# A change to a kernel

A Trainium2 kernel in raw Bass. Each change is traced through the code before it is run; then its result is given, and at the end why.

## The inputs

From the reference program:

~~~python
D_MODEL = 1024
BATCH = 1
SEQ = 512
DEPTH = 2
HEAD_DIM = 64
GRID_W = 64
BLOCK = 128
NA_HEADS = 8
NA_ROW_K = 8
NA_COL_K = 16
SW_Q_HEADS = 8
SW_KV_HEADS = 2
SW_WINDOW = 128
DIFF_HEADS = 4
N_BRANCH = 3
BRANCH_W = 512
D_FF = 2816
ROPE_THETA = 10000.0
EPS = 1e-6
NEG = -1e30
A_W = NA_HEADS * HEAD_DIM
B_QW = SW_Q_HEADS * HEAD_DIM
B_KVW = SW_KV_HEADS * HEAD_DIM
C_QKW = 2 * DIFF_HEADS * HEAD_DIM
C_VW = DIFF_HEADS * 2 * HEAD_DIM
SPLIT_SIZES = (A_W, A_W, A_W, B_QW, B_KVW, B_KVW, C_QKW, C_QKW, C_VW, N_BRANCH * D_MODEL)
IN_COLS = sum(SPLIT_SIZES)
DEPTH_2 = 1
N_META = 16
NEG_INF = -1e30
SWA_WINDOW = 128
SWA_Q_HEADS = 8
SWA_KV_HEADS = 2
SWA_GROUP = SWA_Q_HEADS // SWA_KV_HEADS
FOX_HEADS = 8
LRU_WIDTH = D_MODEL // 2
LRU_BLOCKS = 8
LRU_BLOCK_DIM = LRU_WIDTH // LRU_BLOCKS
CONV_WIDTH = 4
LRU_C = 8.0
REL_BUCKETS = 32
REL_MAX_DIST = 128
D_FF_2 = ((-(-8 * D_MODEL // 3)) + 255) // 256 * 256
IN_COLS_2 = sum(SPLIT_SIZES_2)
_drawn_inputs = setup_inputs
def setup_inputs(seed=0):
    out = dict(first_inputs(seed))
    for name, value in second_inputs(seed + 1).items():
        if name != "x":
            out[name + "_2"] = value
    return out
def setup_inputs(seed=0):
    import zlib
    import numpy as np
    out = dict(_drawn_inputs(seed))
    spreads = {}
    factors = {'sw_sink': 8.0,
     'rel_bias_table_2': 3.363,
     'norm_mix_2': 4.657,
     'swa_sinks_2': 200.0,
     'conv_b_2': 3.486,
     'lru_b_r_2': 32.579,
     'lru_b_i_2': 8.0,
     'norm_ffn_2': 7.299}
    for name, (base, spread) in spreads.items():
        noise = np.random.default_rng([zlib.crc32(name.encode()), seed]).standard_normal(out[name].shape)
        drawn = base * np.exp(spread * noise) if base else spread * noise
        out[name] = __import__('jax').numpy.asarray(drawn.astype(out[name].dtype))
    for name, factor in factors.items():
        out[name] = (out[name] * factor).astype(out[name].dtype)
    return out
~~~

## The kernel

This version passes the check below. Parts that the changes do not touch are left out, as marked.

~~~python
import math
from contextlib import ExitStack
import numpy as np
import concourse.bass as bass
from concourse import mybir
F32 = mybir.dt.float32
F32R = mybir.dt.float32r
ALU = mybir.AluOpType
ACT = mybir.ActivationFunctionType
AX = mybir.AxisListType
MUL, ADD, SUB, MAX, MIN = ALU.mult, ALU.add, ALU.subtract, ALU.max, ALU.min
P = 128
D = 1024
KT = 8
# ... lines 15 to 57 left out
def pack(x):
# ... lines 59 to 81 left out
    brs.append(np.stack([tiles_t(b[0][PAIRED]), tiles_t(b[1]), tiles_t(b[2])]))
# ... lines 83 to 111 left out
    for t, (q0, k0) in enumerate(((0, 0), (16, 8), (48, 32))):
        q, k = np.arange(P)[:, None], np.arange(2 * P)[None, :]
        qc, kc = q0 + q % 16, k0 + k % 32
        dr, dc = k // 32 - q // 16 + 7, kc - qc + 15
        start = np.clip(qc - 8, 0, 48)
        np.copyto(out["rpb"][..., 256 * t:256 * t + 256], x["na_rpb"][:, :, dr, np.clip(dc, 0, 30)],
                  where=(kc >= start) & (kc < start + 16))
    lw = np.zeros((2, 4, P, P), f)
    for i, name in enumerate(("lru_w_r_2", "lru_w_i_2")):
# ... lines 121 to 164 left out
class Job:
    def __init__(self, at, tag, first, pieces, kt, banks, chunks):
        self.at, self.tag, self.first, self.pieces = at, tag, first, pieces
        self.kt, self.banks, self.chunks = kt, banks, chunks
        self.kind = tag[0]
        self.last = first + len(pieces) - 1
# ... lines 171 to 177 stand in the diff
            self.now.append(done)
            cum += q
            first = done
# ... lines 181 to 187 stand in the diff
    return {0: 0, 2: 1, 3: 2, 5: 3, 7: 4}.get(v)
def layer_of(v):
    return {0: 0, 1: 0, 2: 0, 3: 1, 4: 1, 5: 1, 6: 2, 7: 2}[v]
PRE = [("f1pre", 0), ("mpre", 0), ("f2pre", 0), ("f1pre", 1), ("mpre", 1), ("f2pre", 1), ("mpre", 2), ("fpre", 2)]
POST = [("f1post", 0), ("mpost", 0), ("f2post", 0), ("f1post", 1), ("mpost", 1), ("f2post", 1)]
def plan():
    jobs, pieces = {}, []
    def add(tag, name, idx, kt, banks, chunks):
        mine = [(name, idx, k0, min(8, kt - k0)) for k0 in range(0, kt, 8)]
        jobs[tag] = Job(len(jobs), tag, len(pieces), mine, kt, banks, chunks)
        pieces.extend(mine)
        return jobs[tag]
    fills = {}
    for v in range(8):
# ... lines 202 to 206 left out
        if w is not None:
# ... lines 208 to 215 left out
            continue
# ... lines 217 to 222 left out
        def proj(st, which, p, i, banks):
            return add((which, v, st, p), win, of(i), 8, banks, C2 if blk2 and which == "k" else C1)
        def values(st, idx):
            for kc in range(4):
                name = "wv2" if blk2 else "wv"
                tag = ("v", v, st, kc)
                piece = (name, idx + (kc,), 0, 8)
                jobs[tag] = Job(len(jobs), tag, len(pieces), [piece], 2, [], [])
                pieces.append(piece)
        def branch(n, m, banks=None):
            return add(("br", v, n, m), "wbr", (l, n, m), 4, banks or ring(6), C1)
        if not blk2:
            proj("C", "q", 0, 14, [0])
            proj("C", "k", 0, 18, [1])
            gate(2, 0, [2])
            proj("C", "q", 1, 15, [3])
            proj("C", "k", 1, 19, [4])
# ... lines 240 to 242 left out
            fills[v, "C"] = Fill([gate(2, m, [i % 2]) if a == "g" else proj("C", a, m, (14 if a == "q" else 18) + m, [i % 2])
                                  for i, (a, m) in enumerate(order)], [3] * 12 + [2] * 4)
            proj("B", "k", 0, 12, ring(6))
            proj("B", "q", 0, 8, ring(6))
# ... lines 247 to 252 left out
            fills[v, "B"] = Fill([gate(1, m, [i % 2]) if a == "g" else proj("B", a, m, 8 + m, [i % 2])
                                  for i, (a, m) in enumerate(order)], [2] * 2 + [1] * 8 + [2, 1] * 4 + [1] * 6 + [0] + [1] * 6 + [0])
            proj("A", "q", 0, 0, ring(6))
            proj("A", "k", 0, 4, ring(6))
# ... lines 257 to 260 left out
            fills[v, "A"] = Fill([gate(0, m, [i % 2]) if a == "g" else proj("A", a, m, (0 if a == "q" else 4) + m, [i % 2])
                                  for i, (a, m) in enumerate(order)], ([2] * 4 + [1] * 4) * 3 + [1, 0] * 4)
# ... lines 263 to 266 left out
        else:
            proj("S", "k", 0, 4, ring(6, 2))
            proj("S", "q", 0, 0, ring(6))
# ... lines 270 to 273 left out
            fills[v, "S"] = Fill([gate(0, m, [i % 2]) if a == "g" else proj("S", a, m, m, [i % 2])
                                  for i, (a, m) in enumerate(order)], [1] * 32)
            add(("fl", v), win, of(14), 8, ring(6, 2), C2)
            for p in range(2):
                proj("F", "q", p, 6 + p, ring(6))
                proj("F", "k", p, 10 + p, ring(6, 2))
            values("F", ())
# ... lines 281 to 287 stand in the diff
                branch(1, m)
            for m in range(4):
                add(("yc", v, m), win, of(19 + m), 8, ring(6), C1)
            for m in range(2, KT):
# ... lines 292 to 304 left out
    return jobs, pieces, fills
def key_range(i):
    return (0, X0) if i == 0 else (X0 + P * (i - 1), X0 + P * i)
class Units:
    def __init__(self, name, units, lag, per_pair):
        self.name, self.units, self.lag, self.per_pair = name, units, lag, per_pair
        self.n = len(units)
        self.wait = 5 if name == "B" else 2
ATT = {
# ... lines 314 to 319 left out
def span_of(st, kts):
    if st == "F":
        return 0, key_range(kts[-1])[1]
    if st == "A":
        return 0, 256
    return key_range(kts[0])[0], key_range(kts[-1])[1]
def head_of(x):
    return x // 2 + 4 * (x % 2)
def build(nc, T, OUT, CUM, VAL):
    JOBS, PIECES, FILLS = plan()
    ctx = ExitStack()
    with ctx:
# ... lines 332 to 415 left out
        def v_cols(st, x):
            if st in "BS":
                return slice(0, P)
            return slice(P * x, P * x + P) if st == "C" else slice(P * (x // 2), P * (x // 2) + P)
# ... lines 420 to 426 stand in the diff
        def grid(ap):
            return ap.rearrange("p (r c) -> p r c", c=64)
        def scores_of(st, n, k0, k1):
            if st == "A":
# ... lines 431 to 454 left out
        def reach(job, s=0):
            return min(job.first + s + 3, len(PIECES) - 1)
        def fill_reach(fill, n):
            now = fill.now[n] if n < len(fill.now) else len(fill.jobs)
            return reach(fill.jobs[now]) if now < len(fill.jobs) else min(fill.jobs[-1].last + 4, len(PIECES) - 1)
# ... lines 460 to 474 left out
        def half_of(job, c):
            if len(job.chunks) == 2:
                c0, cn = job.chunks[c]
# ... lines 478 to 485 left out
        class S:
# ... lines 487 to 492 left out
            aa = Signal(ctx.enter_context(nc.semaphore("s_act_dense")))
# ... lines 494 to 516 left out
        signals = [S.mm, S.sc, S.tp, S.pv, S.st, S.hi, S.aa, S.ex, S.pt, S.an, S.lo, S.dv, S.sx, S.dn, S.pl, S.par,
# ... lines 518 to 534 left out
        def tensor_program(E):
            e, held = E.e, {}
            def take(b, signal, *event):
                if b in held:
                    E.wait_ge(*held[b])
                held[b] = (signal, *event)
# ... lines 541 to 546 left out
            def dense(job, v, operand, only=None):
                xh, xl = {"u": (uh, ul), "g": (gh, gl), "o": (obh, obl), "m": (uh, ul)}[operand]
                n = 0
                for s, (_, _, k0, kn) in enumerate(job.pieces):
                    p = job.first + s
                    E.wait_ge(S.lo, "lo", p)
                    for c, (c0, cn) in enumerate(job.chunks):
# ... lines 554 to 558 left out
                        for k in range(kn):
# ... lines 560 to 570 left out
                            if k == kn - 1:
                                ends = [("job", job.tag, c)] if kk == job.kt - 1 else []
                                if c == len(job.chunks) - 1:
                                    ends.append(("piece", p))
                                if ends:
                                    i.then_inc(*S.mm.up(*ends))
# ... lines 577 to 594 left out
            def group_halves(jobs, v):
                for c in range(2):
# ... lines 597 to 599 left out
                    for k in range(KT):
                        for job in jobs:
# ... lines 602 to 607 left out
                            if k == 7 and (c == 1 or len(job.chunks) == 2):
                                ends = [("job", job.tag, c if len(job.chunks) == 2 else 0)]
                                if c == 1:
                                    ends.append(("piece", p))
                                i.then_inc(*S.mm.up(*ends))
                        if c == 0:
                            if k == 2:
                                sums_half(v - 1, 1)
                            elif k == 5:
# ... lines 617 to 630 left out
            def sums_pre(v):
                take(6, S.an, "sd", "pre", v)
                E.wait_ge(S.dn, "acc", "pre", v)
                E.wait_ge(S.an, "sq", "pre", v, 7)
                sums(tiles(v)).then_inc(*S.st.up(("sums", "pre", v)))
            def spread_pre(v):
                take(7, S.an, "rb", "pre", v)
                E.wait_ge(S.dn, "rt", "pre", v)
                spread(range(1, 5), 8, 7, 0).then_inc(*S.st.up(("rb", "pre", v)))
                if v == 6:
                    take(6, S.an, "rb0", "pre", v)
                    spread([0], 8, 6, 64).then_inc(*S.st.up(("rb0", "pre", v)))
            def sums_half(v, c):
                take(6, S.an, "sd", "post", v, c)
# ... lines 645 to 647 left out
            def spread_half(v, c):
                take(7 - c, S.dn, "res", v, 7, c)
                E.wait_ge(S.dn, "rt", "post", v, c)
                spread(HALVES[c], 24, 7 - c, 0).then_inc(*S.st.up(("rb", "post", v, c)))
            def end(v, operand):
                jobs = held_of(v)
                for job in jobs:
# ... lines 655 to 657 left out
                for job in jobs:
                    for _ in dense(job, v, operand, 1):
# ... lines 660 to 662 left out
                        elif n == 3:
                            spread_half(v, 0)
            def begin(v, jobs, after, more):
                if v == 0:
                    for job in jobs:
                        run(job, v)
                elif v == 7:
                    group(jobs, v)
                else:
                    group_halves(jobs, v)
# ... lines 673 to 691 left out
            def out(v):
                jobs = [JOBS["out", v, m] for m in range(KT)]
                group_out(jobs[:3], v)
                for job in jobs[3:] if v == 6 else jobs[3:5]:
# ... lines 696 to 698 left out
            def group_out(jobs, v):
                for job in jobs:
                    take(job.banks[0], *freed(job, 0))
                for k in range(KT):
                    for job in jobs:
# ... lines 704 to 706 left out
                        w1, w2 = wh[:, p % 4, P * k:P * k + P], wl[:, p % 4, P * k:P * k + P]
                        i = three(bank(job.banks[0]), w1, w2, uh[:, k, X0:TW], ul[:, k, X0:TW], k == 0, k == 7)
                        if k == 7:
# ... lines 710 to 721 stand in the diff
                            u1, u2 = uh[:, kk, tokens(j)], ul[:, kk, tokens(j)]
                            mm(bank(vb[j]), u1, w1, kk == 0, False)
                            mm(bank(vb[j]), u1, w2, False, False)
                            last = mm(bank(vb[j]), u2, w1, False, kk == 7)
                        ends = [("vv", v, st, j)] if kc == 3 else []
                        if j == 4:
                            ends.append(("piece", p))
                        if ends:
                            last.then_inc(*S.mm.up(*ends))
            def values_turned(v, st):
                b = 6
                take(b, S.aa, "vv", v, st, 1)
                E.wait_ge(S.dv, "ev", ("t", v, st), len(JOBS["t", v, st].chunks) - 1)
                E.wait_ge(S.id, "id")
                for j in range(1, 5):
                    i = e.transpose(bank(b, P * (j - 1), P * j), tmp[:, 3, tokens(j)], ident[:, :])
                i.then_inc(*S.tp.up(("vv", v, st, 1)))
                if v == 6:
                    take(7, S.aa, "vv", v, st, 0)
                    i = e.transpose(bank(7, 0, P)[0:16, :], tmp[:, 3, 0:16], ident[:, :])
                    i.then_inc(*S.tp.up(("vv", v, st, 0)))
            def scores(v, st, n, b, q, ka, kb, done, *events):
                x, j, kts = ATT[st].units[n]
# ... lines 745 to 751 left out
                k0, k1 = span_of(st, kts)
# ... lines 753 to 761 left out
            def attention(v, st, fill):
                A = ATT[st]
                jobs = iter(fill.jobs)
                now, left = iter(()), [0]
                def filler(steps):
                    nonlocal now
                    for _ in range(steps):
                        if left[0] == 0:
                            job = next(jobs)
                            now, left[0] = dense(job, v, "o" if job.kind == "br" else "u"), job.kt // 2 * len(job.chunks)
                        next(now)
                        left[0] -= 1
                for n in range(A.n + A.lag + 4):
                    if n < A.n:
                        x, j, kts = A.units[n]
# ... lines 777 to 780 left out
                        if st == "C":
                            for s in range(2):
                                b = (2, 4, 5)[(2 * n + s) % 3]
                                take(b, S.ex, "exp", v, st, n, s)
                                scores(v, st, n, b, qs[s], *ks[s], S.sc, (st, v, n, s))
                        else:
                            b = 4 if st == "F" and j == 4 else 4 + n % 2
                            take(b, S.sx, "max", v, st, n)
                            if st == "F" and j == 4:
                                take(5, S.sx, "max", v, st, n)
                            scores(v, st, n, b, qs[hh], *ks[hh], S.sc, (st, v, n))
                    if n < len(fill.quota):
                        filler(fill.quota[n])
                    if st == "S" and n == 1:
                        values_turned(v, "S")
                    u = n - A.lag
                    if 0 <= u < A.n:
# ... lines 798 to 805 stand in the diff
                        b = 6 + u % 2
                        take(b, S.an, "c_sum", v, x)
                        E.wait_ge(S.an, "c_out", v, x)
                        for q in range(4):
                            i = mm(bank(b, q, q + 1), oblf[:, x, X0 + P * q:X0 + P * q + P], ones[:, 0:1], True, True)
                        i.then_inc(*S.st.up(("c_sum", v, x)))
            def turned(v, st, u):
                A = ATT[st]
                x, j, kts = A.units[u]
                E.wait_ge(S.id, "id")
                E.wait_ge(S.ex if st == "F" else S.sx, "p", v, st, u)
                b = 6 + u % 2
                take(b, S.pt, "pt", v, st, u)
                if 0 in kts:
                    b0, c0 = (6 + u % 2, 384) if st == "S" else (2, 0)
                    if st == "F":
                        take(2, S.pt, "pt0", v, st, u)
                    i = e.transpose(bank(b0, c0, c0 + P)[0:16, :], scores_of(st, u, 0, 16), ident[:, :])
                    i.then_inc(*S.tp.up(("pt0", v, st, u)))
                for a in kts:
                    if a > 0:
                        k0, k1 = key_range(a)
                        if st == "A":
                            k0, k1 = P * (a - 1), P * a
                        i = e.transpose(bank(b, P * (a - 1), P * a), scores_of(st, u, k0, k1), ident[:, :])
                i.then_inc(*S.tp.up(("pt", v, st, u)))
            def weighted(v, st, u):
                A = ATT[st]
                x, j, kts = A.units[u]
                vc = v_cols(st, x)
                for t in (tiles(v) if st in "CAF" else tiles(v)[-4:][:1] + tiles(v)[:-4]):
                    E.wait_ge(S.aa, "vv", v, st, t)
                if 0 in kts:
                    E.wait_ge(S.pt, "pt0", v, st, u)
                E.wait_ge(S.pt, "pt", v, st, u)
                b = 3 if st in "CF" else (3, 2)[x % 2]
                if j == 1:
                    if st == "C":
                        take(b, S.an, "c_out", v, x)
                    else:
                        take(b, S.dv, "ol", v, st, x)
                c = slice(P * (j - 1), P * j)
                if st == "A":
                    E.wait_ge(S.vi, "windows", v)
                    q = window(j)[0]
                    out = grid(bank(b))[:, :, q:q + 16]
                    for r in range(2):
                        i = mm(out, window_values(j, r)[:, vc], PT[:, 3 + r, c], r == 0, r == 1)
                    i.then_inc(*S.pv.up((st, v, u)))
                    return
                for a in kts:
                    i = mm(bank(b, c.start, c.stop), V[:, a, vc], PT[:, a, c], a == kts[0], a == kts[-1])
                i.then_inc(*S.pv.up((st, v, u)))
# ... lines 859 to 863 left out
            def mixer(v):
# ... lines 865 to 870 left out
                for x in range(4):
                    run(late[x], v)
                    if x == 2:
                        values_turned(v, "B")
                    b = 6 + (x + 1) % 2
                    take(b, S.dv, "c_n", v, x)
# ... lines 877 to 891 left out
            def mixer_2(v):
# ... lines 893 to 901 left out
                E.wait_ge(S.dv, "cum")
# ... lines 903 to 937 left out
        def scalar_program(E):
# ... lines 939 to 976 left out
            def boundary(v):
                held, p0 = held_of(v), first_of(v + 1)
                y, scale = (y_u, 1.0) if ffn_of(v) is not None else (y_x, 0.5)
                def last(job, c):
# ... lines 981 to 983 left out
                    act(y[:, m, half(c)], o, ACT.Identity, scale=pcol(*POST[v], m)).then_inc(*S.aa.up(("y", v, m, c)))
# ... lines 985 to 1011 left out
            def ffn(v):
# ... lines 1013 to 1016 left out
                for i, job in enumerate(order):
# ... lines 1018 to 1022 left out
                    for c, (c0, cn) in enumerate(job.chunks):
                        if job.kind == "gate":
                            z = tmp[:, f % 2, c0:c0 + cn]
                            E.wait_ge(S.dv, "ev", job.tag, c)
                            act(z, z, ACT.Silu).then_inc(*S.aa.up(("silu", v, f, c)))
# ... lines 1028 to 1052 left out
            def out(v):
                last = 0 if v < 6 else 2
                cols = slice(X0, TW)
                E.wait_ge(S.mm, "job", ("g", v, last, 7), len(JOBS["g", v, last, 7].chunks) - 1)
                for k in range(KT):
                    for c in range(len(JOBS["out", v, 0].chunks)):
                        E.wait_ge(S.pl, "macc", v, last, k, c)
                    act(uh[:, k, cols], macc[:, k, cols], ACT.Copy).then_inc(*S.aa.up(("mh", v, k)))
# ... lines 1061 to 1077 left out
            def tanh(v, n, m):
# ... lines 1079 to 1083 left out
                for c, (c0, cn) in enumerate(job.chunks):
                    g = gate_buf(v, n, m)[:, c0:c0 + cn]
                    E.wait_ge(S.dv, "ev", job.tag, c)
                    act(g, g, ACT.Tanh, scale=0.5, bias=bias).then_inc(*S.aa.up(("tanh", v, n, m, c)))
            def stack(tag):
# ... lines 1089 to 1102 left out
                i.then_inc(*S.aa.up(("cp", tag)))
            def values(v, st, before):
# ... lines 1105 to 1107 left out
                vb = values_banks(v, st)
                for j in tiles(v):
                    r = slice(0, 16 if j == 0 else P)
                    E.wait_ge(S.mm, "vv", v, st, j)
                    if j == 0:
                        E.wait_ge(S.dv, "zero")
                    act(V[r, j, :], bank(vb[j])[r], ACT.Copy, scale=small[r, 8 + j:9 + j]).then_inc(
                        *S.aa.up(("vv", v, st, j)))
            def values_turned(v, st, before):
                if before is not None:
                    E.wait_ge(*before)
                E.wait_ge(S.tp, "vv", v, st, 1)
                act(V[:, 1:5, 0:P], bank(6).rearrange("p (j d) -> p j d", d=P), ACT.Copy).then_inc(
                    *S.aa.up(("vv", v, st, 1)))
                if v == 6:
                    E.wait_ge(S.tp, "vv", v, st, 0)
                    E.wait_ge(S.dv, "zero")
                    act(V[0:16, 0, 0:P], bank(7, 0, P)[0:16], ACT.Copy).then_inc(*S.aa.up(("vv", v, st, 0)))
            def exponential(v, st, n):
                x, j, kts = ATT[st].units[n]
# ... lines 1128 to 1141 left out
                k0, k1 = span_of(st, kts)
# ... lines 1143 to 1148 left out
            def scaled(v, st, n):
                x, j, kts = ATT[st].units[n]
                if st == "F":
                    k0, k1 = span_of(st, kts)
# ... lines 1153 to 1155 left out
            def turned(v, st, u):
                A = ATT[st]
                x, j, kts = A.units[u]
                if u >= len(A.units) // (4 if st == "C" else 8):
                    E.wait_ge(S.pv, st, v, u - len(A.units) // (4 if st == "C" else 8))
                big = [i for i in kts if i > 0]
                b = 6 + u % 2
                if 0 in kts:
                    b0, c0 = (b, 384) if st == "S" else (2, 0)
                    E.wait_ge(S.tp, "pt" if st == "S" else "pt0", v, st, u)
                    E.wait_ge(S.dv, "zero")
                    act(PT[0:16, 0, P * (j - 1):P * j], bank(b0, c0, c0 + P)[0:16, :], ACT.Copy).then_inc(
                        *S.pt.up(("pt0", v, st, u)))
                a, z = big[0], big[-1] + 1
                to = 2 if st == "A" else 0
                E.wait_ge(S.tp, "pt", v, st, u)
                act(PT[:, a + to:z + to, P * (j - 1):P * j],
                    bank(b, P * (a - 1), P * (z - 1)).rearrange("p (i q) -> p i q", q=P), ACT.Copy).then_inc(
                    *S.pt.up(("pt", v, st, u)))
            def outputs(v, st, u):
                A = ATT[st]
                x, j, kts = A.units[u]
# ... lines 1178 to 1186 left out
                    E.wait_ge(S.pv, st, v, u)
                    if st == "F":
                        E.wait_ge(S.mm, "job", ("br", v, 0, 7), 0)
                    act(obh[rows, t, X0:TW], bank(b)[rows, :], ACT.Copy).then_inc(*S.an.up(("oh", v, st, x)))
# ... lines 1191 to 1200 stand in the diff
                            tanh(*job.tag[1:])
                    for job in fill.ended(n - A.wait):
# ... lines 1203 to 1209 stand in the diff
                    if st == "C" and 0 <= u - 3 < A.n and A.units[u - 3][1] == 4:
                        x = A.units[u - 3][0]
                        E.wait_ge(S.st, "c_sum", v, x)
                        act(small[:, 32 + 4 * x:36 + 4 * x], bank(6 + (u - 3) % 2, 0, 4), ACT.Copy).then_inc(
# ... lines 1214 to 1219 left out
            def mixer(v):
# ... lines 1221 to 1241 left out
                for x in range(4):
# ... lines 1243 to 1249 left out
                    if x == 2:
                        values_turned(v, "B", (S.pv, "C", v, 15))
# ... lines 1252 to 1261 left out
                for kc in range(1, 4):
                    ahead(reach(JOBS["v", v, "A", kc]))
# ... lines 1264 to 1270 left out
            def mixer_2(v):
# ... lines 1272 to 1275 left out
                stack(("k", v, "S", 0))
                stack(("q", v, "S", 0))
                tanh(v, 0, 0)
# ... lines 1279 to 1285 stand in the diff
                act(cumb[0:8, 0, :], cumb[0:8, 0, :], ACT.Exp, scale=-1.0).then_inc(*S.an.up(("ls", "cum")))
                for p in range(2):
                    ahead(reach(JOBS["q", v, "F", p]))
                    if p:
# ... lines 1290 to 1294 left out
                for kc in range(1, 4):
                    ahead(reach(JOBS["v", v, "F", kc]))
                values(v, "F", (S.pv, "S", v, 31))
                E.wait_ge(S.tp, "ci")
                act(ci[:, :, :], bank(6, 0, 40).rearrange("p (j h) -> p j h", h=8), ACT.Copy).then_inc(*S.aa.up(("ci",)))
# ... lines 1300 to 1305 left out
                for m in range(4):
                    for a, (name, row) in enumerate((("br", 8), ("bi", 12))):
                        for c, (c0, cn) in enumerate(C2):
                            E.wait_ge(S.st, "lg", m, a, c)
                            act(lru[:, row + m, c0:c0 + cn], bank(4 + c, 0, cn), ACT.Sigmoid,
                                bias=pcol(name, 2, m)).then_inc(*S.aa.up(("lg", m, a, c)))
                ahead(reach(JOBS["yc", v, 1]))
                E.wait_ge(S.dn, "decay")
                for m in range(4):
                    for c in range(2):
                        E.wait_ge(S.aa, "lg", m, 0, c)
                    act(lru[:, m, 0:TW], lru[:, 8 + m, 0:TW], ACT.Tanh, scale=par[:, NC8 + m:NC8 + m + 1])
                for m in range(4):
                    r = lru[:, 8 + m, 0:TW]
                    act(r, r, ACT.Exp, scale=par[:, C8 + m:C8 + m + 1]).then_inc(*S.aa.up(("decay", m)))
                def gelu(m):
                    b = tmp[:, 4 + m % 2, X0:TW]
                    E.wait_ge(S.dv, "gelu", m, 1)
                    act(b, b, ACT.Tanh, scale=math.sqrt(2.0 / math.pi)).then_inc(*S.aa.up(("gelu", m)))
# ... lines 1325 to 1331 left out
                for m in range(4):
                    E.wait_ge(S.dv, "room", m)
                    act(tmp[:, m, :], tmp[:, m, :], ACT.Sqrt).then_inc(*S.aa.up(("room", m)))
# ... lines 1335 to 1338 left out
                for m in range(4):
                    E.wait_ge(S.dv, "gelu", m, 3)
                    act(obh[:, m, X0:TW], lru[:, 4 + m, X0:TW], ACT.Copy).then_inc(*S.aa.up(("lru", m)))
# ... lines 1342 to 1356 left out
            for v in range(8):
                if ffn_of(v) is not None:
                    ffn(v)
                elif v == 6:
# ... lines 1361 to 1365 left out
        def vector_program(E):
            e, cut, turned = E.e, [0], {}
# ... lines 1368 to 1374 left out
            def gather(kind, v, m, c=None):
# ... lines 1376 to 1378 left out
                mine = () if c is None else (c,)
                E.wait_ge(S.an, "sq", kind, v, m, *mine)
# ... lines 1381 to 1384 left out
                if m > 1:
                    E.wait_ge(S.dn, "gathered", kind, v, m - 1, *(mine if m == 6 else ()))
                events = [("gathered", kind, v, m, *mine)]
                if m == 6 and kind == "post":
                    events += [("acc", kind, v, i) for i in ((0, 1) if c is None else (c,))]
                elif m == 6:
# ... lines 1391 to 1398 left out
            def rstd(v):
                j0 = tiles(v)[0]
# ... lines 1401 to 1406 left out
            def boundary(v):
# ... lines 1408 to 1413 left out
                for c in range(2):
                    cols = half(c)
                    for m in range(KT + 1):
# ... lines 1417 to 1419 left out
                        elif c == 0 and m == 6:
                            rstd_half(v, 1)
                        if m < KT:
                            E.wait_ge(S.st, "rb", "post", v, c)
                            E.wait_ge(S.aa, "y", v, m, c if m in [job.tag[2] for job in held] else 0)
# ... lines 1425 to 1431 left out
                            low(v + 1, m - 1, c)
                        if c == 0 and m in (1, 2):
                            ahead(p0 + m)
                ahead(p0 + 3)
# ... lines 1436 to 1444 stand in the diff
                    if v == 6:
                        E.wait_ge(S.an, "rb0", "pre", v)
                    if kind == "q":
                        i = stt(tmp[:, temp_of(tag), c0:c0 + cn], ps, 0.125, r, MUL, MUL)
                    elif kind == "k":
                        i = tt(tmp[:, temp_of(tag), c0:c0 + cn], ps, r, MUL)
                    elif kind == "t":
                        i = tt(tmp[:, 3, c0:c0 + cn], ps, r, MUL)
                    elif kind == "fl":
                        i = tt(tmp[0:8, 0, c0:c0 + cn], ps[0:8], r[0:8], MUL)
                    elif kind == "xc":
                        i = tt(lru[:, tag[2], 3 + c0:3 + c0 + cn], ps, r, MUL)
                    elif kind == "yc":
                        i = tt(lru[:, 4 + tag[2], c0:c0 + cn], ps, r, MUL)
                    elif kind == "gate":
                        i = tt(tmp[:, tag[2] % 2, c0:c0 + cn], ps, r, MUL)
                    else:
                        n, m = tag[2:]
                        if v < 6 and n == 0:
                            E.wait_ge(S.pl, "macc", v, 0 if m > 3 else 1, m - 4 if m > 3 else m, 0)
                        elif v == 6 and (n, m // 2) in ((1, 1), (1, 2), (1, 3), (2, 0), (2, 1), (2, 2), (2, 3)):
                            E.wait_ge(S.pl, "macc", v, n if m > 1 else 1, m - 2 if m > 1 else 6 + m, len(job.chunks) - 1)
                        i = tt(gate_buf(v, n, m)[:, c0:c0 + cn], ps, r, MUL)
                    i.then_inc(*S.dv.up(("ev", tag, c)))
            def ffn(v):
# ... lines 1470 to 1472 left out
                def low_g(f):
                    for c, (c0, cn) in enumerate(order[0].chunks):
                        E.wait_ge(S.aa, "gh", v, f, c)
                        tt(gl[:, f, c0:c0 + cn], tmp[:, 2 + f % 2, c0:c0 + cn], gh[:, f, c0:c0 + cn], SUB).then_inc(
                            *S.dv.up(("g", v, f, c)))
                def up(job):
                    f = job.tag[2]
                    for c, (c0, cn) in enumerate(job.chunks):
# ... lines 1481 to 1485 left out
                for i, job in enumerate(order):
                    if i in (0, 3):
                        ahead(reach(order[3]))
                    elif i > 3:
                        ahead(reach(job))
                    if job.kind == "gate":
                        evacuate(job, v)
# ... lines 1493 to 1500 left out
                    elif v == 0 and i == 4:
                        lambdas_end()
                    elif i > 4:
                        next(side, None)
                for m in range(KT if v == 7 else 7):
# ... lines 1506 to 1512 left out
                    if v == 7:
                        for c, (c0, cn) in enumerate(job.chunks):
# ... lines 1515 to 1598 left out
            def rope(job, v):
# ... lines 1600 to 1603 left out
                for dst, table in ((temp_of(tag), cos), (turn, sin)):
                    if dst == turn and turn in turned:
                        E.wait_ge(S.rp[turn == 2], "roped", turned[turn])
# ... lines 1607 to 1612 left out
            def stack(tag):
                which, v, st, p = tag
                src, cols = tmp[:, temp_of(tag), :], cols_of(v) if which == "k" else slice(X0, TW)
                E.wait_ge(S.aa, "cp", tag)
# ... lines 1617 to 1628 left out
            def maximum(v, st, n):
                x, j, kts = ATT[st].units[n]
# ... lines 1631 to 1637 left out
                k0, k1 = span_of(st, kts)
# ... lines 1639 to 1646 left out
                if st == "F":
                    E.wait_ge(S.aa, "ci")
                    E.wait_ge(S.tb[x % 2], "cum", x)
# ... lines 1650 to 1662 left out
                elif st == "B":
# ... lines 1664 to 1673 left out
            def normalise(v, st, n):
                x, j, kts = ATT[st].units[n]
                k0, k1 = span_of(st, kts)
                ee, l, d = scores_of(st, n, k0, k1), sm(n, 2), sm(n, 3)
                E.wait_ge(S.ex, "exp", v, st, n)
                if st in "BS":
                    E.wait_ge(S.ex, "es", v, st, n)
                    tt(l, l, sm(n, 4), ADD).then_inc(*S.sx.up(("sum", v, st, n)))
                    E.wait_ge(S.sx, "sum", v, st, n)
# ... lines 1683 to 1699 left out
            def rest(v, st, u):
                x, j, kts = ATT[st].units[u]
# ... lines 1702 to 1707 left out
            def attention(v, st, fill):
                A = ATT[st]
                for n in range(A.n + A.lag + 4):
# ... lines 1711 to 1717 left out
                    else:
                        if n < A.n:
                            maximum(v, st, n)
                        if 0 <= n - 1 < A.n:
# ... lines 1722 to 1734 stand in the diff
                            stack(job.tag)
            def gated(job):
                _, v, n, m = job.tag
                for c, (c0, cn) in enumerate(job.chunks):
                    g = gate_buf(v, n, m)[:, c0:c0 + cn]
                    E.wait_ge(S.mm, "job", job.tag, c)
                    E.wait_ge(S.aa, "tanh", v, n, m, c)
                    stt(g, g, 1.0, bank(job.banks[c], 0, cn), ADD, MUL).then_inc(*S.dv.up(("ev", job.tag, c)))
            def low_m(v, k):
                E.wait_ge(S.aa, "mh", v, k)
                tt(ul[:, k, X0:TW], macc[:, k, X0:TW], uh[:, k, X0:TW], SUB).then_inc(*S.dv.up(("m", v, k)))
            def merge(v, n, m):
                if ("g", v, n, m) in INLINE:
                    ahead(reach(JOBS["g", v, n, m]))
                    evacuate(JOBS["g", v, n, m], v)
# ... lines 1750 to 1754 left out
            def mixer(v):
# ... lines 1756 to 1761 left out
                evacuate(JOBS["g", v, 2, 0], v)
# ... lines 1763 to 1805 left out
                for x in range(4):
# ... lines 1807 to 1811 left out
                    else:
                        evacuate(JOBS[late[x]], v)
# ... lines 1814 to 1826 left out
                evacuate(JOBS[q], v)
# ... lines 1828 to 1840 left out
            def cumulate():
# ... lines 1842 to 1850 left out
                e.tensor_tensor_scan(cumt[:, :], ones_, z, 0.0, MUL, ADD).then_inc(*S.dv.up(("cum",)))
            def mixer_2(v):
# ... lines 1853 to 1913 left out
                def room(m):
                    E.wait_ge(S.aa, "decay", m)
# ... lines 1916 to 1918 left out
                def scan(m):
                    E.wait_ge(S.aa, "room", m)
# ... lines 1921 to 1925 left out
                def gelu(m, step):
# ... lines 1927 to 1938 left out
                    elif step == 2:
                        E.wait_ge(S.aa, "gelu", m)
# ... lines 1941 to 1975 left out
                def low_lru(m):
                    E.wait_ge(S.aa, "lru", m)
# ... lines 1978 to 2017 left out
        def gpsimd_program(E):
            e = E.e
            tt = e.tensor_tensor
            def ffn(v):
                for f in range(FT):
                    for c, (c0, cn) in enumerate(JOBS["gate", v, f].chunks):
                        z = tmp[:, f % 2, c0:c0 + cn]
                        E.wait_ge(S.aa, "silu", v, f, c)
# ... lines 2026 to 2043 left out
            def values_out(v):
                for j in range(1, 5):
                    E.wait_ge(S.aa, "vv", v, "A", j)
# ... lines 2047 to 2085 left out
            def sums(x):
# ... lines 2087 to 2090 left out
                E.wait_ge(S.rv, "cum")
                src = bass.AP(CUM.tensor, x * TW, [[0, P], [1, TW]])
                e.dma_start(cumb[:, x % 2, :], src).then_inc(*S.tb[x % 2].land(("cum", x)))
            def mixer_2(v):
# ... lines 2095 to 2097 left out
                E.wait_ge(S.dv, "cum")
                e.dma_start(CUM, cumt[:, :]).then_inc(*S.rv.land(("cum",)))
# ... lines 2100 to 2103 left out
                for m in range(4):
                    for c in range(2):
                        E.wait_ge(S.aa, "lg", m, 1, c)
# ... lines 2107 to 2203 left out
def program(nc, arrays):
    T = {k: nc.dram_tensor(f"in_{k}", list(v.shape), F32, kind="ExternalInput").ap() for k, v in arrays.items()}
    out = nc.dram_tensor("out_t", [KT, P, 512], F32, kind="ExternalOutput").ap()
    cum = nc.dram_tensor("cum_d", [8, TW], F32, kind="Internal").ap()
# ... lines 2208 to 2219 left out
~~~

## The check

Each version is built for the chip and then run in the instruction-level simulator with its race detector on. The run must end, and the outputs must be finite and agree with the reference within bounds. A version can fail by a data race, a semaphore race, a deadlock, NaN or inf, wrong values, a read of memory that it has not written, or a refusal by the build. The simulator fills memory that was never written with NaN and refuses most reads of bytes that still belong to an earlier tile.

## Change 1, to the kernel above

~~~diff
--- before.py
+++ after.py
@@ -171,7 +171,7 @@
 class Fill:
     def __init__(self, jobs, quota):
         self.jobs, self.quota = jobs, quota
-        self.ends, self.now = [], []
+        self.ends, self.now, self.firsts = [], [], []
         cum, done = 0, 0
         sizes = [j.kt // 2 * len(j.chunks) for j in jobs]
         for q in quota:
@@ -181,7 +181,11 @@
             while done < len(jobs) and cum >= sum(sizes[:done + 1]):
                 done += 1
             self.ends.append(jobs[first:done])
+            halfway = [sum(sizes[:i]) + j.kt // 2 for i, j in enumerate(jobs)]
+            self.firsts.append([j for j, h in zip(jobs, halfway) if len(j.chunks) == 2 and cum - q < h <= cum])
         assert done == len(jobs) and cum == sum(sizes), (done, len(jobs), cum, sum(sizes))
+    def begun(self, n):
+        return self.firsts[n] if 0 <= n < len(self.firsts) else []
     def ended(self, n):
         return self.ends[n] if 0 <= n < len(self.ends) else []
 def ffn_of(v):
@@ -281,7 +285,7 @@
             mine = [branch(0, m, [m % 2]) for m in range(KT)]
             mine += [proj("F", "q", 2, 8, [0]), proj("F", "k", 2, 12, [1, 0]), proj("F", "q", 3, 9, [1]), proj("F", "k", 3, 13, [0, 1])]
             mine += [gate(1, m, [m]) for m in range(2)]
-            fills[v, "F"] = Fill(mine, [3] * 4 + [2] * 8 + [2, 1] * 4 + [1] * 8)
+            fills[v, "F"] = Fill(mine, [2] * 8 + [3] * 4 + [2] * 6 + [1, 0, 1, 0, 1, 1, 0, 1, 0, 1, 0, 1, 0, 1])
             for m in range(4):
                 add(("xc", v, m), win, of(15 + m), 8, ring(6, 2), C2)
             for m in range(2):
@@ -420,7 +424,7 @@
         def tiles(v):
             return [0, 1, 2, 3, 4] if v == 6 else [1, 2, 3, 4]
         def values_banks(v, st):
-            return {1: 5, 2: 6, 3: 7, 4: 3} if st == "C" else {j: 3 + i for i, j in enumerate(tiles(v))}
+            return {1: 5, 2: 6, 3: 7, 4: 3} if st == "C" else {j: 3 + i for i, j in enumerate(tiles(v) if st == "A" else [4, 1, 2, 3, 0])}
         def tokens(j):
             q0 = 0 if j == 0 else X0 + P * (j - 1)
             return slice(q0, q0 + P)
@@ -710,12 +714,12 @@
                             i.then_inc(*S.mm.up(("job", job.tag, 0), ("piece", p)))
             def values(v, st):
                 vb = values_banks(v, st)
-                for j in tiles(v):
-                    take(vb[j], S.aa, "vv", v, st, j)
                 for kc in range(4):
                     p = JOBS["v", v, st, kc].first
                     E.wait_ge(S.lo, "lo", p)
                     for j in tiles(v):
+                        if kc == 0:
+                            take(vb[j], S.aa, "vv", v, st, j)
                         for k2 in range(2):
                             kk = 2 * kc + k2
                             w1, w2 = wh[:, p % 4, 512 * k2:512 * k2 + 512], wl[:, p % 4, 512 * k2:512 * k2 + 512]
@@ -798,8 +802,11 @@
                         turned(v, st, u)
                     u = n - A.lag - 2
                     if 0 <= u < A.n:
-                        x, j, kts = A.units[u]
-                        weighted(v, st, u)
+                        if st != "F":
+                            weighted(v, st, u)
+                        elif A.units[u][1] > 1:
+                            for i in (u - 1, u) if A.units[u][1] == 2 else (u,):
+                                weighted(v, st, i)
                     u = n - A.lag - 4 + 1
                     if st == "C" and 0 <= u < A.n and A.units[u][1] == 4:
                         x = A.units[u][0]
@@ -1191,10 +1198,14 @@
             def attention(v, st, fill):
                 A = ATT[st]
                 for n in range(A.n + A.lag + 4):
+                    if st == "F" and 0 <= n - A.lag < A.n:
+                        turned(v, st, n - A.lag)
                     if n < A.n:
                         exponential(v, st, n)
                     if 0 <= n - 1 < A.n:
                         scaled(v, st, n - 1)
+                    if (st, n) == ("S", 1):
+                        values_turned(v, "S", None)
                     ahead(fill_reach(fill, n))
                     for job in fill.ended(n - 1):
                         if job.kind == "g":
@@ -1203,7 +1214,7 @@
                         if job.kind in "qk":
                             stack(job.tag)
                     u = n - A.lag
-                    if 0 <= u < A.n:
+                    if st != "F" and 0 <= u < A.n:
                         turned(v, st, u)
                     if 0 <= u - 2 < A.n:
                         outputs(v, st, u - 2)
@@ -1279,7 +1290,6 @@
                 ahead(reach(JOBS["t", v, "S"]))
                 tanh(v, 0, 1)
                 tanh(v, 0, 2)
-                values_turned(v, "S", None)
                 attention(v, "S", FILLS[v, "S"])
                 ahead(reach(JOBS["fl", v]))
                 E.wait_ge(S.dn, "ls", "cum", 0)
@@ -1436,9 +1446,11 @@
                 for m in range(1, 7):
                     gather("pre", v + 1, m)
                 ahead(p0 + 5)
-            def evacuate(job, v):
+            def evacuate(job, v, only=None):
                 kind, tag = job.kind, job.tag
                 for c, (c0, cn) in enumerate(job.chunks):
+                    if only not in (None, c):
+                        continue
                     ps, r = bank(job.banks[c], 0, cn), rb[:, 0, c0:c0 + cn]
                     E.wait_ge(S.mm, "job", tag, c)
                     E.wait_ge(S.an, "rb", "pre", v)
@@ -1722,13 +1734,15 @@
                             normalise(v, st, n - 1)
                         if 0 <= n - A.lag - 3 < A.n:
                             rest(v, st, n - A.lag - 3)
+                    for job in fill.begun(n - 1):
+                        evacuate(job, v, 0)
                     for job in fill.ended(n - 1):
                         if st in "CB" and job.kind in "qk":
                             rope(job, v)
                         elif job.kind == "br":
                             gated(job)
                         else:
-                            evacuate(job, v)
+                            evacuate(job, v, len(job.chunks) - 1)
                     ahead(fill_reach(fill, n))
                     for job in fill.ended(n - A.wait):
                         if job.kind in "qk":
~~~

### Trace

1. The hunks in order.
   - `Fill` gains `firsts` and `begun(n)`: two-chunk jobs, keyed by the iteration in which half their steps are done.
   - The block-2 F fill gets a new quota over PSUM banks 0 and 1.
   - `values_banks` outside "C" and "A" becomes `[4,1,2,3,0]` over banks 3 to 7.
   - Tensor `values`: `take` moves inside the `kc == 0` pass.
   - Tensor `attention`, F only: the j=1 `weighted` is issued just before the j=2 one.
   - Scalar `attention`, F: `turned` moves ahead of `exponential(n)`. S: `values_turned` moves to n=1.
   - Scalar `mixer_2` loses the early `values_turned`.
   - Vector `evacuate` gains `only`; its attention loop evacuates chunk 0 from `begun(n-1)` and the last chunk from `ended(n-1)`.

2. Quota sum. Sizes are `kt // 2 * len(chunks)`: eight branches at 2 = 16, q2 4, k2 8, q3 4, k3 8, two gates at 4 = 8; total 48. The new list is 16 + 12 + 12, and the tail `[1,0,1,0,1,1,0,1,0,1,0,1,0,1]` holds eight ones; total 48 in 32 entries. The builder's assertion on `cum == sum(sizes)` holds.

3. `firsts`. k2 starts at step 20, halfway 24. Cumulative: n=8 19, n=9 22, n=10 25, n=11 28. So `firsts[10]=[k2]` and `ends[11]=[k2]`. k3 starts at 32, halfway 36: n=13 32, n=15 36, n=17 40, so `firsts[15]`, `ends[17]`. `dense` has the chunk loop outside the k loop and a single piece for kt=8, so chunk 0's `("job", tag, 0)` fires after four steps, matching `kt // 2`. Each "ev" event is raised once: c=0 from `begun`, c=1 from `ended`. A one-chunk job gets `only=0`, its sole chunk. Nothing is skipped or doubled.

4. Could a bank be overwritten early? Branch m runs at n=m in bank m%2 and is freed by `gated` at vector n=m+1; the reuse is two iterations later. q2 (bank 0, steps 17-20) is evacuated at vector n=10. k2 chunk 0 is in bank 1; chunk 1 (bank 0, step 25) falls at tensor n=10 and so needs that vector n=10 evacuation.

5. Does that close a cycle? Vector n=10 first does `maximum(10)`, whose scores tensor issues before `filler`; `normalise(9)`, which needs the exponential of scalar n=9; and `rest(7-lag)`. Scalar n=9 needs tensor `turned(9-lag)`, in tensor n=9. `rest` is the delicate part: if it waited for a j=1 unit it would wait for tensor n=10's `weighted`, after `filler`. Its lines are left out; the printed `take(b, S.dv, "ol", v, st, x)` names the event per head, taken at j=1, which fits a drain once a head's j=4 is done. On the printed lines no cycle forms.

6. The other takes: q3 (bank 1, step 29, n=12) follows k2 chunk 0, evacuated at n=11. k3 chunk 0 (bank 0, step 33, n=14) follows k2 chunk 1, at n=12. k3 chunk 1 (bank 1, step 37, n=16) follows q3, at n=14. The gates start at n=18 and n=25, after evacuations at 16 and 18. All are earlier iterations. The chunk-0 evacuation reads a different bank from the one tensor fills with chunk 1, so the Trainium skill's bank-collision rule is respected.

7. Are operands ready and old ones finished? k2 is stacked at n=11+2=13, for unit 16; k3 at 19, for unit 24. q3 is stacked at n=15, one earlier than before, when pair 1's last unit is 15. Vector's `maximum(15)` and scalar's `exponential(15)` precede that stack in their loops, and both sit behind the scores of unit 15. Those readers have finished.

8. Could k2's chunk 0 (vector n=11) overwrite q2's temporary, whose stack comes later in n=11? That needs `temp_of` to give q and k one slot; its lines are left out. `mixer_2` stacks k and q of S back to back, and the C fill at 3 steps an iteration evacuates neighbouring projections before the two-iteration delay ends, so separate slots are indicated.

9. F's delayed `weighted`. Trips: u=0 skipped; u=1 issues units 0 and 1; u=2 and 3 alone; u=4 skipped; u=29 issues 28 and 29; u=31 issues 31. Order stays ascending, so `S.pv` events keep their order. Does PT reuse survive? Scalar `turned(u)` waits for `S.pv` of unit u-4. For j=1 that is raised at tensor iteration (u-3)+lag+2 = n-1. It is an explicit wait on an earlier iteration, so neither race nor cycle.

10. F's moved `turned(n-lag)` waits for tensor's transposes in tensor n, which need `S.ex` "p" of unit n-lag, raised by `scaled` at scalar iteration n-lag+1. With a lag of 2 or more that is an earlier iteration; F's lag is in left-out lines. Tensor reaches the transposes after `scores(n)` and `filler(n)`, neither needing `exponential(n)`.

11. `outputs` waits for branch 7 before overwriting `obh`. Branch 7 now ends at tensor n=7 instead of 5. The first F output is at scalar n=lag+5, at least 7, and that filler depends only on vector n=6 and earlier weight pieces. No loop.

12. `values` for F: `{4:3, 1:4, 2:5, 3:6, 0:7}`; only tiles 0 and 4 swap banks. Tensor and scalar both call the function, so they agree. Each bank is taken before its first matmul at kc=0, and tile 4 remains last for the "piece" event. Bank 6 still holds tile 3 before `ci`. Later takes of 3 and 7 wait on the recorded "vv" events.

13. S `values_turned`: scalar reaches it at n=1 after `exponential(1)`, which needs scores 0 and 1; tensor issues both before its own `values_turned` at n=1. `weighted` waits for "vv" of tiles 1 and 0. Later `turned` takes of banks 6 and 7 wait on the recorded events.

14. Weighing: the riskiest new access is k2's chunk 1 into bank 0 at tensor n=10, in the iteration whose vector pass drains q2. `take` orders it, and `scores` preceding `filler` keeps it free of a cycle. The left-out `rest`, `temp_of` and F lag leave some risk of deadlock or wrong values. The forecast is that the version passes.

Verdict before the run: it passes the check (chance of passing: 77 in 100).

### Result

The version passed the check. It also gave the right result on a Trainium2 chip.

## Why change 1 passed

A near version deadlocked:

~~~text
DeadlockException: Deadlock detected!
simulate(): machine quiescent with 22 timeline(s) still parked — deadlock:
  Core 0: PE waits for DVE, DVE waits for PE.
  Core 0: PE is stuck at I-15040 (Matmult, kernel.py:
~~~

From that version to this one:

~~~diff
--- before.py
+++ after.py
@@ -172,5 +172,5 @@
     def __init__(self, jobs, quota):
         self.jobs, self.quota = jobs, quota
-        self.ends, self.now = [], []
+        self.ends, self.now, self.firsts = [], [], []
         cum, done = 0, 0
         sizes = [j.kt // 2 * len(j.chunks) for j in jobs]
@@ -182,5 +182,9 @@
                 done += 1
             self.ends.append(jobs[first:done])
+            halfway = [sum(sizes[:i]) + j.kt // 2 for i, j in enumerate(jobs)]
+            self.firsts.append([j for j, h in zip(jobs, halfway) if len(j.chunks) == 2 and cum - q < h <= cum])
         assert done == len(jobs) and cum == sum(sizes), (done, len(jobs), cum, sum(sizes))
+    def begun(self, n):
+        return self.firsts[n] if 0 <= n < len(self.firsts) else []
     def ended(self, n):
         return self.ends[n] if 0 <= n < len(self.ends) else []
@@ -280,5 +284,5 @@
             values("F", ())
             mine = [branch(0, m, [m % 2]) for m in range(KT)]
-            mine += [proj("F", "k", 2, 12, [0, 1]), proj("F", "q", 2, 8, [0]), proj("F", "k", 3, 13, [1, 0]), proj("F", "q", 3, 9, [1])]
+            mine += [proj("F", "q", 2, 8, [0]), proj("F", "k", 2, 12, [1, 0]), proj("F", "q", 3, 9, [1]), proj("F", "k", 3, 13, [0, 1])]
             mine += [gate(1, m, [m]) for m in range(2)]
             fills[v, "F"] = Fill(mine, [2] * 8 + [3] * 4 + [2] * 6 + [1, 0, 1, 0, 1, 1, 0, 1, 0, 1, 0, 1, 0, 1])
@@ -1443,7 +1447,9 @@
                     gather("pre", v + 1, m)
                 ahead(p0 + 5)
-            def evacuate(job, v):
+            def evacuate(job, v, only=None):
                 kind, tag = job.kind, job.tag
                 for c, (c0, cn) in enumerate(job.chunks):
+                    if only not in (None, c):
+                        continue
                     ps, r = bank(job.banks[c], 0, cn), rb[:, 0, c0:c0 + cn]
                     E.wait_ge(S.mm, "job", tag, c)
@@ -1729,4 +1735,6 @@
                         if 0 <= n - A.lag - 3 < A.n:
                             rest(v, st, n - A.lag - 3)
+                    for job in fill.begun(n - 1):
+                        evacuate(job, v, 0)
                     for job in fill.ended(n - 1):
                         if st in "CB" and job.kind in "qk":
@@ -1735,5 +1743,5 @@
                             gated(job)
                         else:
-                            evacuate(job, v)
+                            evacuate(job, v, len(job.chunks) - 1)
                     ahead(fill_reach(fill, n))
                     for job in fill.ended(n - A.wait):
~~~

The tightest place is bank 0 in the new F quota. Tensor issues `scores` of an iteration before its `filler`. Vector runs `maximum(v, st, n)` before it evacuates `fill.ended(n - 1)`. So filler at n may reuse a bank drained by vector at n, but not one drained at n+1.

The protecting line puts `proj("F", "q", 2, 8, [0])` before `proj("F", "k", 2, 12, [1, 0])`. q2 takes steps 17 to 20, ends at n=9 and is drained at vector n=10; k2's second chunk takes bank 0 at step 25, in n=10. `scores(10)` is already issued, so the wait is met.

In the near version k2 with `[0, 1]` takes steps 17 to 24 and ends at n=10. Step 25, still n=10, starts q2 in bank 0 and needs k2's chunk 0, drained only at vector n=11, after `maximum(11)`. That needs `scores(11)`, which tensor issues after this filler. This matches "PE waits for DVE, DVE waits for PE"; that the stuck Matmult is q2's first is likely, since the message does not name it.

By count, `fill.begun(n - 1)` alone would also break that cycle, draining chunk 0 at vector n=10 (not run). The rule comes from the code's loop orders.

The trace in hindsight. Step 4 decided it, with step 5: k2's chunk 1 enters bank 0 at n=10 against q2's evacuation at vector n=10. That is the bank and iteration where the near version locks. The recount agrees: cumulative steps 19, 22, 25, 28 at n=8 to 11, and 32, 36, 40 at n=13, 15, 17.

Steps 5, 8 and 10 rested on the left-out `rest`, `temp_of` and F lag; step 8's separate slots were a guess. The pass settles that the simulated run met no cycle through `rest` and no race over those slots, and the chip run gave the right result.

To carry over. When a fill's quota or job order changes, find each step that reuses a PSUM bank and compare its iteration with the consumer's evacuation: here filler at n could rely on vector at n, but not at n+1, because vector first waits for the next scores.
